# A change to a kernel

A Trainium2 kernel in Tile for eight cores. Each change is traced through the code before it is run; then its result is given, and at the end why.

## The inputs

From the reference program:

~~~python
D_MODEL = 1024
BATCH = 1
SEQ = 2048
DEPTH = 1
HEAD_DIM = 64
D_MIX = D_MODEL
D_RWKV = D_MIX // 2
D_FOX = D_MIX - D_RWKV
H_RWKV = D_RWKV // HEAD_DIM
H_FOX = D_FOX // HEAD_DIM
DECAY_LORA = 64
AAA_LORA = 64
Q_BLOCK = 128
NORM_EPS = 1e-6
GN_EPS = 64e-5
RW_COLS = 3 * D_RWKV + DECAY_LORA + AAA_LORA
FOX_COLS = 3 * D_FOX + H_FOX
GATE_COLS = D_MIX
D_IN_PROJ = RW_COLS + FOX_COLS + GATE_COLS
kernel_name = "hymba_rwkv7_fox_hybrid"
_first_inputs = setup_float32
_narrow_inputs = setup_float32
~~~

The reference program's inputs, by name, type and shape, before any split over the cores:

~~~text
x: bfloat16 [1, 2048, 1024]
norm_g: bfloat16 [1, 1024]
w_in: bfloat16 [1, 1024, 4232]
rw_mu: bfloat16 [1, 1664]
rw_w_up: bfloat16 [1, 64, 512]
rw_w0: bfloat16 [1, 512]
rw_a_up: bfloat16 [1, 64, 512]
rw_a0: bfloat16 [1, 512]
rw_k_k: bfloat16 [1, 512]
rw_k_a: bfloat16 [1, 512]
rw_r_k: bfloat16 [1, 8, 64]
rw_gn_g: bfloat16 [1, 512]
rw_gn_b: bfloat16 [1, 512]
fox_q_g: bfloat16 [1, 64]
fox_k_g: bfloat16 [1, 64]
fox_b_f: bfloat16 [1, 8]
w_out: bfloat16 [1, 1024, 1024]
final_g: bfloat16 [1024]
~~~

## The kernel

This version passes the check below. Parts that the changes do not touch are left out, as marked.

~~~python
import math
from itertools import zip_longest
import numpy as np
import ml_dtypes
import concourse.bass as bass
import concourse.tile as tile
from concourse import mybir
F32 = mybir.dt.float32
BF = mybir.dt.bfloat16
ACT = mybir.ActivationFunctionType
ALU = mybir.AluOpType
AX = mybir.AxisListType
GROUPS = [list(range(8))]
NEG = -1.0e30
def input_shard_spec():
    every = ("core_a", "core_b", "hbm")
    spec = {nm: (None, every) for nm in ("rw_w0", "rw_a0", "rw_k_k", "rw_k_a", "rw_gn_g", "rw_gn_b")}
    spec["rw_r_k"] = (None, every, None)
    spec["rw_w_up"] = (None, None, every)
    spec["rw_a_up"] = (None, None, every)
    return spec
def _constants():
    i = np.arange(128)
    eye = np.eye(128)
    same = (i[:, None] // 64) == (i[None, :] // 64)
    s = (i % 64)[:, None]
    t = np.arange(64)[None, :]
    cols = {}
    cols["ident"] = eye
    cols["mq"] = np.where(i[None, :] > i[:, None], NEG, 0.0)
    cols["mk"] = np.where(i[None, :] < i[:, None], NEG, 0.0)
    cols["ones"] = same * 1.0
    cols["swap"] = np.roll(eye, 64, axis=1)
# ... lines 34 to 38 left out
    def level(row, col, l):
        return ((row >> (l + 1)) == (col >> (l + 1))) & (((row >> l) & 1) == 1) & (((col >> l) & 1) == 0)
# ... lines 41 to 49 left out
def kernel(tc, ins, outs):
    nc = tc.nc
    out = outs[0]
    x = ins["x"]
    w_in = ins["w_in"]
    const_np, where = _constants()
    ncol = const_np.shape[1]
    ctab = nc.inline_tensor(const_np.astype(ml_dtypes.bfloat16), name="ctab")
    ftab_np = np.zeros((128, 144), np.float32)
    ftab_np[0:8, 0:8] = np.triu(np.ones((8, 8)), 1)
    ftab_np[0:8, 8:16] = 1.0
    i128 = np.arange(128)
    ftab_np[:, 16:144] = (i128[:, None] % 64) == (i128[None, :] % 64)
    ftab = nc.inline_tensor(ftab_np, name="ftab")
    WARM = 12
    mtab_np = np.ones((8, 4), np.float32)
    mtab_np[0, 0] = 0.0
    mtab = nc.inline_tensor(mtab_np, name="mtab")
    from contextlib import ExitStack
    with ExitStack() as es:
        cp = es.enter_context(tc.sbuf_pool(name="cp", bufs=1))
# ... lines 71 to 75 left out
        mid = tc.sbuf_pool(name="mid", bufs=1)
        mp_ = mid.__enter__()
        def T2(name):
            return mp_.tile([128, 1024], BF, name=name)
        early = tc.sbuf_pool(name="early", bufs=1)
        ep_ = early.__enter__()
        def PA(shape=(128, 512), dt=F32):
            return pa.tile(list(shape), dt, name="pa_t", tag="pa")
        def SC(shape=(128, 512), dt=F32):
            return psc.tile(list(shape), dt, name="ps_t", tag="ps")
        pid = nc.partition_id()
        idn = cp.tile([128, 128], BF, name="idn")
        consts = cp.tile([128, ncol - 128], BF, name="consts")
        def C(k):
            a, n = where[k]
            return idn[:] if k == "ident" else consts[:, a - 128:a - 128 + n]
        xa = ep_.tile([128, 2, 1024], BF, name="xa")
        xe = ep_.tile([4, 1024], BF, name="xe")
        def load_x(eng, j, q):
            eng.dma_start(out=xa[q * 64:q * 64 + 64, j, :], in_=x[0, bass.ds(pid * 64 + (j * 2 + q) * 512, 64), :])
        def load_xe(eng, b):
            eng.dma_start(out=xe[b:b + 1, :], in_=x[0, bass.ds(pid * 64 + (b * 512 - 1) if b else (pid * 64 + 511) & 511, 1), :])
        ngr = cp.tile([8, 128], BF, name="ngr")
        rows = cp.tile([12, 64], BF, name="rows")
        wl = ep_.tile([128, 8, 136], BF, name="wl")
        wv = w_in[0].rearrange("(k p) c -> p k c", p=128)
        wt = cp.tile([128, 8, 512], BF, name="wt")
        xm = cp.tile([4, 1], F32, name="xm")
        bfv = cp.tile([8, 1], BF, name="bfv")
        nc.scalar.preload_act_table_set("exp_and_others")
        nc.scalar.dma_start(out=idn[:], in_=ctab[:, 0:128])
        nc.sync.dma_start(out=ngr[:], in_=ins["norm_g"][0, :].rearrange("(k p) -> k p", p=128))
        load_x(nc.sync, 0, 0)
        load_x(nc.scalar, 0, 1)
        nc.sync.dma_start(out=wl[:, :, 0:128], in_=wv[:, :, 1536:1664])
        load_x(nc.scalar, 1, 0)
        load_x(nc.sync, 1, 1)
        nc.scalar.dma_start(out=wl[:, :, 128:136], in_=wv[:, :, 3200:3208])
        load_xe(nc.gpsimd, 0)
        load_xe(nc.gpsimd, 1)
        load_xe(nc.gpsimd, 2)
        load_xe(nc.gpsimd, 3)
        nc.sync.dma_start(out=xm[:], in_=mtab[bass.ds(pid, 1), :].rearrange("o (p c) -> (o p) c", c=1))
        nc.sync.dma_start(out=rows[3:5, :], in_=ins["rw_mu"][0, 1536:1664].rearrange("(i c) -> i c", i=2))
        nc.sync.dma_start(out=rows[0:3, :], in_=ins["rw_mu"][0, 0:1536].rearrange("(i c) -> i c", i=3)[:, bass.ds(pid * 64, 64)])
        for n, nm in enumerate(("rw_k_k", "rw_k_a", "rw_r_k", "rw_w0", "rw_a0", "fox_q_g", "fox_k_g")):
            src = ins[nm][0, :, :] if nm == "rw_r_k" else ins[nm][0:1, :]
            (nc.sync if n % 2 else nc.gpsimd).dma_start(out=rows[5 + n:6 + n, :], in_=src)
        nc.sync.dma_start(out=bfv[:], in_=ins["fox_b_f"][0, :].rearrange("(p o) -> p o", o=1))
        offs = [0, 512, 1024, 2688, 3208, 3720, 1664, 2176]
        def load_w(eng, s):
            eng.dma_start(out=wt[:, :, s * 64:s * 64 + 64], in_=wv[:, :, bass.ds(pid * 64 + offs[s], 64)])
        wup = cp.tile([128, 64], BF, name="wup")
        load_w(nc.sync, 1)
        nc.sync.dma_start(out=wup[0:64, :], in_=ins["rw_w_up"][0])
        nc.sync.dma_start(out=wup[64:128, :], in_=ins["rw_a_up"][0])
        load_w(nc.sync, 0)
        load_w(nc.sync, 2)
        nc.sync.dma_start(out=consts[:], in_=ctab[:, 128:])
        ft = cp.tile([128, 144], F32, name="ft")
        gnr = cp.tile([128, 2, 64], BF, name="gnr")
        eps6 = cp.tile([128, 5], F32, name="eps6")
        for i, v in enumerate((1e-6, 64e-5, -0.5, 10.0 * math.log(2.0), 1e-30)):
            nc.vector.memset(eps6[:, i:i + 1], v)
        qa = cp.tile([128, 2048], BF, name="qa")
        ka = cp.tile([128, 2048], BF, name="ka")
        pv = PA((128, 8), BF)
        nc.tensor.transpose(pv[:], ngr[:], C("ident")[0:8, 0:8])
        ng = cp.tile([128, 8], F32, name="ng")
        nc.vector.tensor_copy(ng[:], pv[:])
        ss = cp.tile([128, 3], F32, name="ss")
        rs = cp.tile([128, 3], F32, name="rs")
        rt = cp.tile([128, 3], F32, name="rt")
        own = [ep_.tile([128, 8, 128], BF, name="own%d" % b) for b in range(2)]
        own_l = ep_.tile([128, 2, 2, 64], BF, name="own_l")
        f_own = ep_.tile([8, 2, 2, 64], F32, name="f_own")
        hp = [hpb.tile([128, 8, 8, 128], BF, name="hp%d" % b, tag="hp%d" % b) for b in range(2)]
        hl = hpb.tile([128, 8, 2, 2, 64], BF, name="hl", tag="hl")
        f_all = cp.tile([8, 256], F32, name="f_all")
        bf32 = cp.tile([8, 1], F32, name="bf32")
        vec = cp.tile([128, 9], F32, name="vec")
        omu = cp.tile([128, 4], F32, name="omu")
        V = lambda i: vec[:, i:i + 1]
        he = ep_.tile([128, 8, 4], BF, name="he")
        pes = ep_.tile([128, 4], F32, name="pes")
        def norm_rows(n, src, i):
            sq = wk.tile([128, 1024], BF, name="sq", tag="sq", bufs=1)
            nc.scalar.activation(sq[0:n], src, ACT.Square, accum_out=ss[0:n, i:i + 1])
            nc.vector.tensor_scalar(rt[0:n, i:i + 1], ss[0:n, i:i + 1], 1.0 / 1024, 1e-6, ALU.mult, ALU.add)
            nc.gpsimd.tensor_tensor(rs[0:n, i:i + 1], rt[0:n, i:i + 1], eps6[0:n, 2:3], ALU.pow)
        def own_piece(j):
            norm_rows(128, xa[:, j, :], j)
            nc.vector.tensor_scalar_mul(xa[:, j, :], xa[:, j, :], rs[:, j:j + 1])
            for k0 in (0, 4):
                pt = PA((128, 4, 128), BF)
                for k in range(4):
                    nc.tensor.transpose(pt[:, k, :], xa[:, j, (k0 + k) * 128:(k0 + k + 1) * 128], C("ident"))
                nc.vector.tensor_tensor(own[j][:, k0:k0 + 4, :], pt[:], ng[:, k0:k0 + 4].unsqueeze(2).to_broadcast([128, 4, 128]), ALU.mult)
        low_done = []
        def own_low(j):
            pl = PA((128, 2, 64))
            for k in range(8):
                nc.tensor.matmul(pl[:], wl[:, k, 0:128], own[j][:, k, :], start=(k == 0), stop=(k == 7))
            lm = wk.tile([128, 2, 64], F32, name="lm", tag="lm", bufs=1)
            nc.scalar.activation(lm[:], pl[:], ACT.Copy, scale=omu[:, 3:4])
            nc.vector.scalar_tensor_tensor(lm[:, :, 1:64], pl[:, :, 0:63], V(3), lm[:, :, 1:64], ALU.mult, ALU.add)
            nc.vector.scalar_tensor_tensor(lm[:, :, 0], pes[:, 2 * j:2 * j + 2], V(3), lm[:, :, 0], ALU.mult, ALU.add)
            nc.scalar.activation(own_l[0:64, j], lm[0:64], ACT.Tanh)
            low_done.append(nc.vector.tensor_copy(own_l[64:128, j], lm[64:128]))
        def own_f(j):
            pf = PA((8, 128))
            for k in range(8):
                nc.tensor.matmul(pf[:], wl[:, k, 128:136], own[j][:, k, :], start=(k == 0), stop=(k == 7))
            nc.vector.tensor_scalar_add(f_own[:, j], pf[:].rearrange("p (q t) -> p q t", q=2), bf32[:])
        own_piece(0)
        norm_rows(4, xe[:], 2)
        nc.vector.tensor_mul(rs[0:4, 2:3], rs[0:4, 2:3], xm[:])
        nc.vector.tensor_scalar_mul(xe[:], xe[:], rs[0:4, 2:3])
        own_piece(1)
        pt = PA((128, 8, 4), BF)
        for k in range(8):
            nc.tensor.transpose(pt[:, k, :], xe[:, k * 128:(k + 1) * 128], C("ident")[0:4, 0:4])
        nc.vector.tensor_tensor(he[:], pt[:], ng[:].unsqueeze(2).to_broadcast([128, 8, 4]), ALU.mult)
        pv = PA((128, 12))
        for h in range(2):
            nc.tensor.matmul(pv[h * 64:h * 64 + 64, :], rows[0:12, :], C("ident")[0:12, 0:12], start=True, stop=True)
        nc.vector.tensor_copy(vec[0:64, 3:4], pv[0:64, 3:4])
        nc.vector.tensor_copy(vec[64:128, 3:4], pv[64:128, 4:5])
# ... lines 204 to 207 left out
        for k in range(8):
            nc.tensor.matmul(ple[:], wl[:, k, 0:128], he[:, k, :], start=(k == 0), stop=(k == 7))
        nc.vector.tensor_copy(pes[:], ple[:])
        own_low(0)
        own_low(1)
        nc.vector.tensor_copy(bf32[:], bfv[:])
        own_f(0)
        own_f(1)
        with tc.collective(replica_groups=GROUPS, shared_outs=[h[:] for h in hp] + [hl[:], f_all[:]], sems=4) as cc:
            def send(b):
                return cc.remote_dma_broadcast_einops(
                    hp[b][:].rearrange("p r k t -> p r (k t)"), own[b][:].rearrange("p k t -> p (k t)"),
                    remote_sem=cc.sems[b], repeat="R p c -> S p R c")
            trig = send(0)
            cc.remote_dma_broadcast_einops(
                hl[:].rearrange("p r j q t -> p r (j q t)"), own_l[:].rearrange("p j q t -> p (j q t)"),
                remote_sem=cc.sems[2], repeat="R p c -> S p R c")
            inc = cc.remote_dma_broadcast_einops(f_all[:], f_own[:].rearrange("p j q t -> p (j q t)"), remote_sem=cc.sems[3], rearrange="R S c -> S R c")
            send(1)
            cc.wait_inc(cc.sems[0], 16, acquire=[hp[0][:]])
            cc.wait_inc(cc.sems[2], 16, acquire=[hl[:]])
            cc.wait_inc(cc.sems[3], inc, acquire=[f_all[:]])
            cc.wait_inc(cc.sems[1], 16, acquire=[hp[1][:]])
        with tc.issue_after(low_done[-1].ins):
            load_w(nc.sync, 6)
            load_w(nc.scalar, 7)
            nc.sync.dma_start(out=ft[:], in_=ftab[:])
            load_w(nc.sync, 3)
            load_w(nc.scalar, 4)
            load_w(nc.sync, 5)
            nc.sync.dma_start(out=gnr[:, 0, :], in_=ins["rw_gn_g"][0, :].partition_broadcast(128))
            nc.sync.dma_start(out=gnr[:, 1, :], in_=ins["rw_gn_b"][0, :].partition_broadcast(128))
        hv = cp.tile([128, 9], F32, name="hv")
        nc.vector.tensor_scalar_mul(hv[:], vec[:], 0.5)
        oka = cp.tile([128, 1], F32, name="oka")
        nc.vector.tensor_scalar(oka[:], V(5), -0.5, 1.0, ALU.mult, ALU.add)
        gq = cp.tile([128, 1], F32, name="gq")
        nc.vector.tensor_copy(gq[64:128], pv[64:128, 11:12])
        nc.vector.tensor_scalar_mul(gq[0:64], pv[0:64, 10:11], 0.125)
        nc.vector.memset(qa[64:128, :], 0.0)
        nc.vector.memset(qa[64:67, :], 1.0)
        nc.vector.memset(ka[64:128, :], 0.0)
        nc.vector.memset(ka[64:70, :], 1.0)
        raw, mix = {}, {}
        for nm in ("r", "k", "v"):
            raw[nm] = mp_.tile([128, 2, 514], BF, name="raw_" + nm)
            nc.vector.memset(raw[nm][0:64, 0, 1:2], 0.0)
            mix[nm] = cp.tile([128, 1024], BF, name="mix_" + nm)
        vfs = cp.tile([128, 1024], BF, name="vfs")
        thw = mp_.tile([128, 16, 66], F32, name="thw")
        nc.vector.memset(thw[:, :, 0:2], 0.0)
        rst = mp_.tile([128, 8, 66], BF, name="rst")
# ... lines 260 to 262 left out
        cs = mp_.tile([128, 16, 66], F32, name="cs")
        ep = mp_.tile([128, 16, 66], BF, name="ep")
        em = mp_.tile([128, 16, 64], BF, name="em")
        ar = cp.tile([128, 2, 16, 64], BF, name="ar")
        nb = cp.tile([128, 16, 64], BF, name="nb")
        kt = cp.tile([128, 16, 64], BF, name="kt")
        rp = cp.tile([128, 16, 64], BF, name="rp")
        ect = cp.tile([128, 16], F32, name="ect")
        kp = cp.tile([128, 1024], BF, name="kp")
        rh = cp.tile([128, 16, 2, 64], BF, name="rh")
        nbt = cp.tile([128, 16, 64], BF, name="nbt")
        ktt = cp.tile([128, 16, 64], BF, name="ktt")
        vt = cp.tile([128, 16, 64], BF, name="vt")
        va = cp.tile([128, 16, 65], BF, name="va")
        nc.vector.memset(va[:, :, 64:65], 2.0)
        am = cp.tile([128, 16, 4, 64], BF, name="am")
        wu = cp.tile([128, 16, 2, 64], BF, name="wu")
        rpr = cp.tile([128, 16, 64], BF, name="rpr")
        pt_ = cp.tile([128, 16, 2, 64], BF, name="pt_")
        qq = cp.tile([128, 16, 64], BF, name="qq")
        H = cp.tile([128, 32, 64], BF, name="H")
        one8 = mp_.tile([8, 4, 64], F32, name="one8")
        nc.vector.memset(one8[:], 1.0)
        nc.vector.memset(one8[:, :, 0:1], 0.0)
        cex = cp.tile([8, 8], F32, name="cex")
        nc.vector.memset(cex[:], 0.0)
        with tc.issue_after(low_done[-1].ins):
            nc.gpsimd.memset(pt_[:], 0.0)
            nc.gpsimd.memset(H[:], 0.0)
        zt = cp.tile([128, 128], BF, name="zt")
        nc.vector.memset(zt[:], 0.0)
        lam = 0.5 * math.exp(-0.5)
        def proj2(s, j):
            p = PA()
            for k in range(8):
                for h in range(2):
                    nc.tensor.matmul(p[h * 64:h * 64 + 64, :], wt[:, k, s * 64:s * 64 + 64], hp[j][:, :, k, h * 64:h * 64 + 64], start=(k == 0), stop=(k == 7))
            return p
        qk = {}
        def projqk(b):
            p = SC()
            q = b % 2
            for k in range(8):
                nc.tensor.matmul(p[:], wt[:, k, 384:512], hp[b // 2][:, :, k, q * 64:q * 64 + 64], start=(k == 0), stop=(k == 7))
            s2 = wk.tile([128, 512], BF, name="s2", tag="b2")
            nc.scalar.activation(s2[:], p[:], ACT.Square)
            qk[b] = p, s2
        def qknorm(b):
            p, s2 = qk[b]
            pn = PA()
            nc.tensor.matmul(pn[:], C("ones"), s2[:], start=True, stop=True)
            ms = wk.tile([128, 512], F32, name="ms", tag="f4", bufs=4)
            nc.scalar.activation(ms[:], pn[:], ACT.Ln, scale=1.0 / 64, bias=eps6[:, 0:1])
            rn = wk.tile([128, 512], F32, name="rn", tag="f4", bufs=4)
            nc.scalar.activation(rn[:], ms[:], ACT.Exp, scale=-0.5)
            bs = slice(b * 512, (b + 1) * 512)
            nc.vector.scalar_tensor_tensor(qa[0:64, bs], p[0:64, :], gq[0:64], rn[0:64, :], ALU.mult, ALU.mult)
            nc.vector.scalar_tensor_tensor(ka[0:64, bs], p[64:128, :], gq[64:128], rn[64:128, :], ALU.mult, ALU.mult)
        def projraw(nm, s, j):
            p = proj2(s, j)
            rw_ = raw[nm]
            nc.scalar.copy(rw_[:, j, 2:514], p[:])
            ms_ = mix[nm][:, j * 512:(j + 1) * 512]
            nc.vector.tensor_scalar_mul(ms_, rw_[:, j, 2:514], omu[:, s:s + 1])
            nc.vector.tensor_copy(rw_[64:128, j, 1:2], rw_[0:64, j, 513:514])
            if j:
                nc.vector.tensor_copy(rw_[0:64, 1, 1:2], rw_[64:128, 0, 513:514])
            nc.vector.scalar_tensor_tensor(ms_, rw_[:, j, 1:513], V(s), ms_, ALU.mult, ALU.add)
        def projv(j):
            p = proj2(3, j)
            nc.scalar.copy(vfs[:, j * 512:(j + 1) * 512], p[:])
        def wa(b):
# ... lines 335 to 337 left out
            thb = wk.tile([128, 512], F32, name="thb", tag="f4", bufs=4)
# ... lines 339 to 347 left out
        def decays(j):
            js = slice(j * 8, j * 8 + 8)
            nc.scalar.activation(ep[:, js], cs[:, js], ACT.Exp, scale=-lam)
            nc.scalar.activation(em[:, js], cs[:, js, 2:66], ACT.Exp, scale=lam)
        HT = lambda name: wk.tile([128, 512], BF, name=name, tag=name, bufs=1)
        half_ = {}
        c3 = lambda a: a.rearrange("p (c t) -> p c t", t=64)
        def kkprep(j):
            kkr = HT("kkr")
            k2 = HT("k2")
            nc.vector.tensor_scalar_mul(kkr[:], mix["k"][:, j * 512:(j + 1) * 512], V(4))
            nc.vector.tensor_mul(k2[:], kkr[:], kkr[:])
            half_[j] = kkr, k2
            kf = HT("kf")
            nc.vector.tensor_scalar(kf[:], tha[:, j * 512:(j + 1) * 512], hv[:, 5:6], oka[:], ALU.mult, ALU.add)
            nc.gpsimd.tensor_mul(kp[:, j * 512:(j + 1) * 512], mix["k"][:, j * 512:(j + 1) * 512], kf[:])
        def kknorm(j):
            kkr, k2 = half_[j]
            pn = PA()
            nc.tensor.matmul(pn[:], C("ones"), k2[:], start=True, stop=True)
            km = wk.tile([128, 512], F32, name="km", tag="f4", bufs=4)
            nc.scalar.activation(km[:], pn[:], ACT.Ln, scale=float(2 ** 20), bias=eps6[:, 4:5])
            kn = wk.tile([128, 512], F32, name="kn", tag="f4", bufs=4)
            nc.scalar.activation(kn[:], km[:], ACT.Exp, scale=-0.5, bias=eps6[:, 3:4])
            na = HT("na")
            nc.vector.tensor_scalar(na[:], tha[:, j * 512:(j + 1) * 512], -0.5, -0.5, ALU.mult, ALU.add)
            kk = HT("kk")
            nc.vector.scalar_tensor_tensor(kk[:], kn[:], 1e12, kkr[:], ALU.min, ALU.mult)
            js = slice(j * 8, j * 8 + 8)
            bs = slice(j * 512, (j + 1) * 512)
            nc.vector.tensor_mul(ar[:, 0, js], c3(kk[:]), ep[:, js, 1:65])
            nb0 = HT("nb0")
            nc.vector.tensor_mul(nb0[:], kk[:], na[:])
            nc.vector.tensor_mul(nb[:, js], c3(nb0[:]), em[:, js])
            nc.vector.tensor_mul(ar[:, 1, js], c3(mix["r"][:, bs]), ep[:, js, 2:66])
            nc.vector.tensor_mul(kt[:, js], c3(kp[:, bs]), em[:, js])
            for h in range(2):
                T0 = j * 8 + h * 4
                for par in range(2):
                    nc.gpsimd.tensor_copy(rp[par * 64:par * 64 + 64, T0:T0 + 4, :], ar[h * 64:h * 64 + 64, 1, j * 8 + par:j * 8 + 8:2, :])
                    q = 1 - par
                    nc.gpsimd.tensor_copy(ect[q * 64:q * 64 + 64, T0:T0 + 4], ep[h * 64:h * 64 + 64, j * 8 + par:j * 8 + 8:2, 65])
        half = lambda d: d.rearrange("p (h m) c -> p m h c", h=2)
        def tok(j, src, dst, eng):
            p = PA((128, 4, 128), BF)
            for m in range(4):
                nc.tensor.transpose(p[:, m, :], src(j * 4 + m), C("ident"))
            eng(half(dst[:, j * 8:j * 8 + 8]), p[:].rearrange("p m (h c) -> p m h c", h=2))
        flat = lambda a: (lambda m: a[:, 2 * m:2 * m + 2, :].rearrange("p c t -> p (c t)"))
        plain = lambda a: (lambda m: a[:, m * 128:(m + 1) * 128])
        def tok_vt(j):
            p = PA((128, 4, 128))
            for m in range(4):
                nc.tensor.matmul(p[:, m, :], plain(mix["v"])(j * 4 + m), C("center"), start=True, stop=True)
            nc.scalar.copy(half(vt[:, j * 8:j * 8 + 8]), p[:].rearrange("p m (h c) -> p m h c", h=2))
        def tok_va(j):
            tok(j, plain(vfs), va[:, :, 0:64], nc.scalar.copy)
        def tok_rh(j):
            tok(j, flat(ar[:, 0]), rh[:, :, 0, :], nc.scalar.copy)
        def tok_nb(j):
            tok(j, flat(nb), nbt[:], nc.scalar.copy)
        def tok_kt(j):
            tok(j, flat(kt), ktt[:], nc.scalar.copy)
        fa = mp_.tile([8, 256], F32, name="fa")
        dd = fa[:].rearrange("p (b t) -> p b t", b=4)
        fb = mp_.tile([8, 256], F32, name="fb")
        fc = mp_.tile([8, 4, 64], F32, name="fc")
        dp = mp_.tile([8, 3, 256], BF, name="dp")
        off = cp.tile([8, 4], F32, name="off")
        lastdma = []
        def fgate_a():
            nc.scalar.activation(fa[:], f_all[:], ACT.Abs)
            nc.scalar.activation(fa[:], fa[:], ACT.Exp, scale=-1.0)
            nc.scalar.activation(fa[:], fa[:], ACT.Ln, bias=1.0)
            nc.gpsimd.tensor_scalar_min(fb[:], f_all[:], 0.0)
            nc.gpsimd.tensor_sub(fb[:], fa[:], fb[:])
            nc.vector.tensor_tensor_scan(fc[:].rearrange("p b t -> p (b t)"), one8[:].rearrange("p b t -> p (b t)"), fb[:], 0.0, ALU.mult, ALU.add)
            nc.vector.tensor_copy(cex[:, 4:8], fc[:, :, 63])
            for b in range(3):
                nc.vector.tensor_add(cex[:, b + 1:b + 2], cex[:, b:b + 1], cex[:, 4 + b:5 + b])
        def fgate_b():
            pc = PA((8, 4))
            nc.tensor.matmul(pc[:], ft[0:8, 0:8], cex[:, 4:8], start=True, stop=False)
            nc.tensor.matmul(pc[:], ft[0:8, 8:16], cex[:, 0:4], start=False, stop=True)
            nc.vector.tensor_copy(off[:], pc[:])
            nc.gpsimd.tensor_add(dd, fc[:], off[:].unsqueeze(2).to_broadcast([8, 4, 64]))
            ddf = fa[:]
            for i in range(3):
                nc.gpsimd.tensor_copy(dp[:, i, :], ddf)
                if i < 2:
                    nc.gpsimd.tensor_sub(ddf, ddf, dp[:, i, :])
            for i in range(3):
                for b in range(4):
                    lastdma.append(nc.sync.dma_start(
                        out=ka[64 + i:65 + i, b * 512:(b + 1) * 512].rearrange("o (r t) -> o r t", t=64),
                        in_=dp[:, i, b * 64:(b + 1) * 64]))
        def chunks(T):
            j, h, m = T // 8, (T % 8) // 4, T % 4
            for par in range(2):
                yield par, j * 8 + 2 * m + par, slice(h * 64, h * 64 + 64), slice(par * 64, par * 64 + 64)
        m4 = C("m4").rearrange("p (g t) -> p g t", t=64)
        b8 = lambda k: C(k).unsqueeze(1).to_broadcast([128, 8, 64])
        def group(g):
            gs = slice(g * 8, g * 8 + 8)
            for n, T0 in enumerate(range(g * 8, g * 8 + 8, 2)):
# ... lines 453 to 458 left out
                if n % 2:
                    at = wk.tile([128, 2, 4, 64], BF, name="at", tag="at", bufs=1)
# ... lines 461 to 465 left out
            A = wk.tile([128, 8, 64], BF, name="A", tag="tm")
# ... lines 467 to 472 left out
            X = wk.tile([128, 8, 64], BF, name="X", tag="X", bufs=4)
            XT = wk.tile([128, 8, 64], BF, name="XT", tag="XT", bufs=4)
            nc.vector.tensor_tensor(X[:], A[:], b8("eye2"), ALU.add)
            cts = {}
            for l in range(1, 6):
                ct = wk.tile([128, 8, 64], BF, name="ct%d" % l, tag="ct%d" % l, bufs=2)
                eng = nc.vector if l < 3 else nc.gpsimd
                eng.tensor_tensor(ct[:], am[:, gs, 0, :], b8("lt%d" % l), ALU.mult)
                cts[l] = ct
                if l == 1:
                    tm = wk.tile([128, 8, 64], BF, name="tm", tag="tm")
# ... lines 484 to 487 left out
            for i in range(8):
                T = g * 8 + i
# ... lines 490 to 492 left out
            for l in range(1, 6):
# ... lines 494 to 499 left out
                Z = wk.tile([128, 8, 64], BF, name="Z", tag="Z")
# ... lines 501 to 506 left out
                if l < 5:
# ... lines 508 to 513 left out
                    Xn = wk.tile([128, 8, 64], BF, name="Xn", tag="X", bufs=4)
                    nc.scalar.copy(Xn[:], p1[:])
                    X = Xn
                XTn = wk.tile([128, 8, 64], BF, name="XTn", tag="XT", bufs=4)
                nc.vector.tensor_tensor(XTn[:], p2[:], XT[:], ALU.add)
                XT = XTn
            yield
            for i0 in range(0, 8, 4):
                p = PA((128, 4, 2, 64))
                for i in range(4):
                    T = g * 8 + i0 + i
# ... lines 525 to 529 left out
            for i in range(8):
                T = g * 8 + i
                for par, c, hsl, psl in chunks(T):
                    nc.tensor.matmul(p[psl, i, :], wu[psl, T, 0, :], nbt[psl, T, :], start=True, stop=True)
            for par in range(2):
                psl = slice(par * 64, par * 64 + 64)
                nc.vector.tensor_tensor(pt_[psl, gs, 1 - par, :], p[psl], C("eye2")[psl].unsqueeze(1).to_broadcast([64, 8, 64]), ALU.add)
            p = PA((128, 8, 64))
            for i in range(8):
                T = g * 8 + i
                for par, c, hsl, psl in chunks(T):
                    nc.tensor.matmul(p[psl, i, :], nbt[psl, T, :], wu[psl, T, 1, :], start=True, stop=False)
                    nc.tensor.matmul(p[psl, i, :], ktt[psl, T, :], vt[psl, T, :], start=False, stop=True)
            nc.scalar.copy(qq[:, gs], p[:])
            p = PA((128, 8, 64))
            for i in range(8):
                T = g * 8 + i
                for par, c, hsl, psl in chunks(T):
                    nc.tensor.matmul(p[psl, i, :], wu[psl, T, 0, :], am[psl, T, 1, :], start=True, stop=True)
            nc.vector.tensor_tensor(rpr[:, gs], p[:], rp[:, gs], ALU.add)
        E_ = mybir.EngineType
        man = tc.manual_schedule(engines={E_.PE, E_.Activation, E_.DVE})
        man.__enter__()
        warm = PA()
        for i in range(WARM):
            nc.tensor.matmul(warm[:], C("ident"), own[1][:, 0:4, :], start=True, stop=True)
        G0, G1_ = group(0), group(1)
        projraw("k", 1, 0)
        wa(0)
# ... lines 559 to 579 left out
        next(G1_)
        tok_rh(0)
        next(G0)
        next(G1_)
# ... lines 584 to 589 left out
        next(G1_)
        tok_nb(0)
        next(G0)
        next(G1_)
        tok_kt(0)
        next(G0)
        tok_vt(1)
# ... lines 597 to 611 left out
        projqk(3)
        next(G0, None)
        next(G1_)
        qknorm(3)
        next(G0, None)
        next(G1_)
        nc.scalar.preload_act_table_set("exp_and_others")
        man.__exit__(None, None, None)
        early.__exit__(None, None, None)
        mid.__exit__(None, None, None)
        lp = es.enter_context(tc.sbuf_pool(name="late", bufs=1, reuse_waits="tile"))
        yt = lp.tile([128, 16, 128], BF, name="yt")
        sgt = lp.tile([128, 16, 128], BF, name="sgt")
        G1 = lp.tile([128, 16, 64], BF, name="G1")
        B1 = lp.tile([128, 16, 64], BF, name="B1")
        bon = lp.tile([128, 16], F32, name="bon")
        rkp = lp.tile([128, 1024], BF, name="rkp")
        vb = lp.tile([128, 16, 64], BF, name="vb")
        gp = [lp.tile([128, 4, 128], BF, name="gp%d" % i) for i in range(2)]
        for g_ in gp:
            nc.gpsimd.memset(g_[:], 0.0)
            nc.gpsimd.memset(g_[:, :, 0:3], 1.0)
        man = tc.manual_schedule(engines={mybir.EngineType.PE})
        man.__enter__()
        def chain():
            for cg in range(31):
                T, par = cg // 2, cg % 2
                q = 1 - par
                qsl = slice(q * 64, q * 64 + 64)
                p = PA((128, 64))
                nc.tensor.matmul(p[:], C("swap"), qq[:, T, :], start=True, stop=(cg == 0))
                if cg:
                    nc.tensor.matmul(p[:], pt_[:, T, :, :], H[:, cg, :], start=False, stop=True)
                nc.scalar.activation(H[qsl, cg + 1, :], p[qsl, :], ACT.Copy, scale=ect[qsl, T:T + 1])
                yield
        def bonus():
            nc.gpsimd.tensor_mul(rkp[:], mix["r"][:], kp[:])
            nc.gpsimd.tensor_scalar(rkp[:], rkp[:], V(6), None, ALU.mult)
            p = SC((128, 8, 128), BF)
            for m in range(8):
                nc.tensor.transpose(p[:, m, :], mix["v"][:, m * 128:(m + 1) * 128], C("ident"))
            for j in range(2):
                nc.scalar.copy(half(vb[:, j * 8:j * 8 + 8]), p[:, j * 4:j * 4 + 4].rearrange("p m (h c) -> p m h c", h=2))
            pb = SC((128, 8, 2))
            for m in range(8):
                nc.tensor.matmul(pb[:, m, :], rkp[:, m * 128:(m + 1) * 128], C("ones")[:, 0:128:64], start=True, stop=True)
            nc.vector.tensor_scalar_mul(
                bon[:].rearrange("p (j h m) -> p j m h", j=2, h=2), pb[:].rearrange("p (j m) h -> p j m h", j=2), 0.5)
        nc.vector.tensor_scalar_mul(gnr[:], gnr[:], 0.5)
        def gates(b):
            p = PA((128, 4, 128))
            q, j = b % 2, b // 2
            for i in range(4):
                if i:
                    yield
                for k in range(8):
                    for e in range(2):
                        nc.tensor.matmul(p[e * 64:e * 64 + 64, i, :], hp[j][:, 2 * i + e, k, q * 64:q * 64 + 64], wt[:, k, 256:384], start=(k == 0), stop=(k == 7))
            th = wk.tile([128, 4, 128], F32, name="th", tag="f4", bufs=4)
            nc.scalar.activation(th[:], p[:], ACT.Tanh, scale=0.5)
            bs = slice(b * 4, b * 4 + 4)
            nc.vector.scalar_tensor_tensor(sgt[:, bs, :], th[:], 1.0, p[:], ALU.add, ALU.mult)
            nc.gpsimd.tensor_tensor(G1[:, bs], sgt[:, bs, 0:64], gnr[:, 0, :].unsqueeze(1).to_broadcast([128, 4, 64]), ALU.mult)
            t1 = wk.tile([128, 4, 64], F32, name="tb", tag="tb", bufs=1)
            nc.gpsimd.tensor_tensor(t1[:], vb[:, bs], bon[:, bs].unsqueeze(2).to_broadcast([128, 4, 64]), ALU.mult)
            nc.gpsimd.tensor_tensor(t1[:], t1[:], gnr[:, 1, :].unsqueeze(1).to_broadcast([128, 4, 64]), ALU.add)
            nc.gpsimd.tensor_tensor(B1[:, bs], t1[:], sgt[:, bs, 0:64], ALU.mult)
        def fox_max(G):
            mp = wk.tile([128, 4, 4], F32, name="mp", tag="mp")
            if G < 3:
                nc.vector.memset(mp[:], NEG)
            for i4 in range(4):
                i = G * 4 + i4
                for kb in range(G + 1):
                    n = 512 if kb < G else (i4 + 1) * 128
                    p = psc.tile([128, 512], F32, name="ps_t", tag="ps")
                    nc.tensor.matmul(p[:, :n], qa[:, i * 128:(i + 1) * 128], ka[:, kb * 512:kb * 512 + n], start=True, stop=(kb < G))
                    if kb == G:
                        nc.tensor.matmul(p[:, n - 128:n], C("ident"), C("mq"), start=False, stop=True)
                    nc.vector.reduce_max(mp[:, i4, kb:kb + 1], p[:, :n], AX.X)
                    yield
            gm = wk.tile([128, 4], F32, name="gm", tag="gm")
            nc.vector.tensor_reduce(gm[:], mp[:], AX.X, ALU.max, negate=True)
            g_ = gp[G % 2]
            for i in range(3):
                nc.vector.tensor_copy(g_[:, :, 3 + i], gm[:])
                if i < 2:
                    nc.vector.tensor_sub(gm[:], gm[:], g_[:, :, 3 + i])
            yield
            p = psc.tile([128, 512], F32, name="pg_t", tag="ps")
            for i4 in range(4):
                nc.tensor.matmul(p[:, i4 * 128:(i4 + 1) * 128], g_[:, i4, :], C("ident"), start=True, stop=True)
            nc.vector.tensor_copy(qa[64:70, G * 512:(G + 1) * 512], p[0:6, :])
        def fox_out(G):
            acc = po.tile([128, 4, 65], F32, name="po_t", tag="po")
            nj = 4 * G + 4
            nc.tensor.matmul(acc[:], zt[:], va[:, 0:4, :], start=True, stop=False)
            es_ = {}
            LAG = 2
            for j in range(nj + LAG):
                if j < nj:
                    q0 = max(0, j - 4 * G) * 128
                    p = PA() if G else SC()
                    diag = j >= 4 * G
                    nc.tensor.matmul(p[:, q0:512], ka[:, j * 128:(j + 1) * 128], qa[:, G * 512 + q0:(G + 1) * 512], start=True, stop=not diag)
                    if diag:
                        nc.tensor.matmul(p[:, q0:q0 + 128], C("ident"), C("mk"), start=False, stop=True)
                    e = wk.tile([128, 512], BF, name="e", tag="e", bufs=4)
                    nc.scalar.activation(e[:, q0:512], p[:, q0:512], ACT.Exp)
                    es_[j] = e
                jj = j - LAG
                if jj >= 0:
                    e = es_.pop(jj)
                    for i4 in range(max(0, jj - 4 * G), 4):
                        nc.tensor.matmul(acc[:, i4, :], e[:, i4 * 128:(i4 + 1) * 128], va[:, jj, :], start=False, stop=(jj == nj - 1 and i4 == 3))
                if j < nj + LAG - 1:
                    yield
            rl = wk.tile([128, 4, 1], F32, name="rl", tag="rl")
            nc.vector.reciprocal(rl[:], acc[:, :, 64:65])
            gs = slice(G * 4, G * 4 + 4)
            ob = lp.tile([128, 4, 64], BF, name="ob%d" % G)
            obs[G] = ob
            nc.vector.tensor_tensor(ob[:], acc[:, :, 0:64], rl[:].to_broadcast([128, 4, 64]), ALU.mult)
        obs = {}
        def fox_gate(G):
            gs = slice(G * 4, G * 4 + 4)
            nc.vector.tensor_tensor(yt[:, gs, 64:128], obs[G][:], sgt[:, gs, 64:128], ALU.mult)
        def rw_out(b):
            bs = slice(b * 4, b * 4 + 4)
            p = PA((128, 4, 64))
            for i in range(4):
                T = b * 4 + i
                for par in range(2):
                    psl = slice(par * 64, par * 64 + 64)
                    o = p[psl, i, :]
                    nc.tensor.matmul(o, am[psl, T, 3, :], vt[psl, T, :], start=True, stop=False)
                    nc.tensor.matmul(o, am[psl, T, 1, :], wu[psl, T, 1, :], start=False, stop=False)
                    nc.tensor.matmul(o, rpr[psl, T, :], H[psl, 2 * T + par, :], start=False, stop=True)
            y2 = wk.tile([128, 4, 64], F32, name="y2", tag="y2")
            nc.scalar.activation(y2[:], p[:], ACT.Square)
            vr = wk.tile([128, 4, 1], F32, name="vr", tag="vr")
            nc.vector.tensor_reduce(vr[:, :, 0], y2[:], AX.X, ALU.add)
            nc.vector.tensor_scalar(vr[:], vr[:], 1.0 / 64, 64e-5, ALU.mult, ALU.add)
            nc.gpsimd.tensor_tensor(vr[:], vr[:], eps6[:, 2:3].unsqueeze(1).to_broadcast([128, 4, 1]), ALU.pow)
            yn = wk.tile([128, 4, 64], BF, name="yn", tag="yn")
            nc.vector.tensor_tensor(yn[:], p[:], vr[:].to_broadcast([128, 4, 64]), ALU.mult)
            nc.vector.tensor_tensor(yn[:], yn[:], G1[:, bs], ALU.mult)
            nc.vector.tensor_tensor(yt[:, bs, 0:64], yn[:], B1[:, bs], ALU.add)
        wo = lp.tile([128, 8, 1024], BF, name="wo")
        xr = lp.tile([128, 4, 512], BF, name="xr")
        fg = lp.tile([128, 512], BF, name="fg")
        with tc.issue_after(lastdma[-1].ins):
            nc.sync.dma_start(out=wo[0:64], in_=ins["w_out"][0, 0:512, :].rearrange("(r p) d -> p r d", p=64))
            nc.sync.dma_start(out=wo[64:128], in_=ins["w_out"][0, 512:1024, :].rearrange("(r p) d -> p r d", p=64))
            for d in range(2):
                ds = slice(d * 64, d * 64 + 64)
                nc.sync.dma_start(out=xr[ds], in_=x[0].rearrange("(b n) c -> n b c", b=4)[bass.ds(pid * 64, 64), :, d * 512:(d + 1) * 512])
                nc.sync.dma_start(out=fg[ds, :], in_=ins["final_g"][d * 512:(d + 1) * 512].partition_broadcast(64))
        og = {}
        ya_all = hpb.tile([128, 4, 8, 64], BF, name="ya_all", tag="hl")
        yas = [ya_all[:, b] for b in range(4)]
        tcc = []
        def tailA(b):
            p = PA((128, 4, 128), BF)
            for i in range(4):
                nc.tensor.transpose(p[:, i, :], yt[:, b * 4 + i, :], C("ident"))
            yo = wk.tile([128, 8, 64], BF, name="yo", tag="yo")
            nc.vector.tensor_copy(yo[:].rearrange("p s t -> p (s t)"), p[:].rearrange("p i t -> p (i t)"))
            cc = tcc[0]
            inc = cc.remote_dma_broadcast_einops(yas[b], yo[:], remote_sem=cc.sems[b], rearrange="R p S t -> S p R t")
            cc.wait_inc(cc.sems[b], inc, acquire=[yas[b]])
        def tailB(b):
            ya = yas[b]
            p = PA()
            for r in range(8):
                for d in range(2):
                    nc.tensor.matmul(p[d * 64:d * 64 + 64, :], ya[:, r, :], wo[:, r, d * 512:(d + 1) * 512], start=(r == 0), stop=(r == 7))
            res = wk.tile([128, 512], F32, name="res", tag="f4", bufs=4)
            nc.vector.tensor_tensor(res[:], p[:], xr[:, b, :], ALU.add)
            sq = wk.tile([128, 1024], BF, name="sq", tag="sq", bufs=1)
            fs = wk.tile([128, 1], F32, name="fs", tag="fs")
            nc.scalar.activation(sq[:, 0:512], res[:], ACT.Square, accum_out=fs[:])
            tst[b] = (res, fs)
        tst = {}
        def tailC(b):
            res, fs = tst[b]
            pf = PA((128, 1))
            nc.tensor.matmul(pf[:], ft[:, 16:144], fs[:], start=True, stop=True)
            fr = wk.tile([128, 1], F32, name="fr", tag="fr")
            nc.vector.tensor_scalar(fr[:], pf[:], 1.0 / 1024, 1e-6, ALU.mult, ALU.add)
            nc.gpsimd.tensor_tensor(fr[:], fr[:], eps6[:, 2:3], ALU.pow)
            oo = wk.tile([128, 512], BF, name="oo", tag="b2")
            nc.vector.scalar_tensor_tensor(oo[:], res[:], fr[:], fg[:], ALU.mult, ALU.mult)
            o = og[b]
            cc = tcc[0]
            inc = cc.remote_dma_broadcast_einops(o, oo[:], remote_sem=cc.sems[4 + b], repeat="R p c -> S p R c")
            cc.wait_inc(cc.sems[4 + b], inc, acquire=[o])
            for d in range(2):
                (nc.sync if d else nc.scalar).dma_start(
                    out=out[0, b * 512:(b + 1) * 512, d * 512:(d + 1) * 512].rearrange("(r t) c -> t r c", r=8), in_=o[d * 64:d * 64 + 64])
        def open_tail():
            for h in range(2):
                t = hpb.tile([128, 8, 8, 128], BF, name="og%d" % h, tag="hp%d" % h)
                v = t[:].rearrange("p r k t -> p (r k t)")
                for e in range(2):
                    og[2 * h + e] = v[:, e * 4096:(e + 1) * 4096].rearrange("p (r c) -> p r c", r=8)
            cm = tc.collective(replica_groups=GROUPS, shared_outs=[ya_all[:]] + [og[b] for b in range(4)], sems=8)
            tcc.append(es.enter_context(cm))
        def run(gen):
            for _ in gen:
                pass
        def steps(gen, n):
            for _ in range(n):
                next(gen, None)
        ch, m0, o0, m1, m2, o1 = chain(), fox_max(0), fox_out(0), fox_max(1), fox_max(2), fox_out(1)
        gt = [gates(b) for b in range(4)]
        units = [lambda: tok_rh(1), lambda: projv(0), lambda: bonus(), lambda: run(gt[0]), lambda: tok_nb(1), lambda: run(gt[1]), lambda: tok_kt(1),
                 lambda: steps(m0, 2), lambda: projv(1), lambda: steps(m0, 2), lambda: tok_va(0), lambda: run(m0), lambda: tok_va(1),
                 lambda: run(gt[2]), lambda: steps(o0, 3), lambda: run(o0), lambda: run(gt[3])]
        for n, u in enumerate(units):
            if n % 2 == 0 or n > 9:
                next(G1_, None)
            steps(ch, 1)
            u()
        run(G1_)
        for i in range(4):
            steps(ch, 1)
            steps(m1, 2)
        steps(ch, 1)
        steps(m2, 1)
        run(m1)
        for i in range(13):
            steps(ch, 1)
            steps(m2, 1)
            if i >= 2:
                steps(o1, 1)
        run(ch)
        run(m2)
        run(o1)
        m3, o2 = fox_max(3), fox_out(2)
        steps(m3, 2)
        rw_out(0)
        steps(m3, 1)
        rw_out(1)
        steps(m3, 2)
        fox_gate(0)
        fox_gate(1)
        steps(m3, 1)
        open_tail()
        steps(o2, 2)
        steps(m3, 2)
        tailA(0)
        tailA(1)
        for i in range(8):
            steps(m3, 1)
            steps(o2, 1)
        steps(m3, 1)
        tailB(0)
        steps(o2, 2)
        run(m3)
        tailB(1)
        steps(o2, 1)
        tailC(0)
        rw_out(2)
        run(o2)
        fox_gate(2)
        rw_out(3)
        tailC(1)
        o3 = fox_out(3)
        steps(o3, 2)
        tailA(2)
        steps(o3, 9)
        tailB(2)
        steps(o3, 3)
        tailC(2)
        run(o3)
        fox_gate(3)
        tailA(3)
        tailB(3)
        tailC(3)
        man.__exit__(None, None, None)
~~~

## The check

Each version is built for the chip and then run in the instruction-level simulator with its race detector on. The run must end, and the outputs must be finite and agree with the reference within bounds. A version can fail by a data race, a semaphore race, a deadlock, NaN or inf, wrong values, a read of memory that it has not written, or a refusal by the build. The simulator fills memory that was never written with NaN and refuses most reads of bytes that still belong to an earlier tile. Tile gives a tile its slot at its first write; tiles of one tag take their slots in the order in which the code first writes them, while other ready work may be reordered; a deadlock over slots is found when the kernel is built.

## Change 1, to the kernel above

~~~diff
--- before.py
+++ after.py
@@ -84,6 +84,9 @@
         def SC(shape=(128, 512), dt=F32):
             return psc.tile(list(shape), dt, name="ps_t", tag="ps")
         pid = nc.partition_id()
+        E_ = mybir.EngineType
+        man0 = tc.manual_schedule(engines={E_.PE, E_.Activation, E_.DVE, E_.Pool, E_.SP})
+        man0.__enter__()
         idn = cp.tile([128, 128], BF, name="idn")
         consts = cp.tile([128, ncol - 128], BF, name="consts")
         def C(k):
@@ -115,23 +118,22 @@
         load_xe(nc.gpsimd, 1)
         load_xe(nc.gpsimd, 2)
         load_xe(nc.gpsimd, 3)
-        nc.sync.dma_start(out=xm[:], in_=mtab[bass.ds(pid, 1), :].rearrange("o (p c) -> (o p) c", c=1))
         nc.sync.dma_start(out=rows[3:5, :], in_=ins["rw_mu"][0, 1536:1664].rearrange("(i c) -> i c", i=2))
         nc.sync.dma_start(out=rows[0:3, :], in_=ins["rw_mu"][0, 0:1536].rearrange("(i c) -> i c", i=3)[:, bass.ds(pid * 64, 64)])
+        nc.sync.dma_start(out=xm[:], in_=mtab[bass.ds(pid, 1), :].rearrange("o (p c) -> (o p) c", c=1))
         for n, nm in enumerate(("rw_k_k", "rw_k_a", "rw_r_k", "rw_w0", "rw_a0", "fox_q_g", "fox_k_g")):
             src = ins[nm][0, :, :] if nm == "rw_r_k" else ins[nm][0:1, :]
             (nc.sync if n % 2 else nc.gpsimd).dma_start(out=rows[5 + n:6 + n, :], in_=src)
-        nc.sync.dma_start(out=bfv[:], in_=ins["fox_b_f"][0, :].rearrange("(p o) -> p o", o=1))
         offs = [0, 512, 1024, 2688, 3208, 3720, 1664, 2176]
         def load_w(eng, s):
             eng.dma_start(out=wt[:, :, s * 64:s * 64 + 64], in_=wv[:, :, bass.ds(pid * 64 + offs[s], 64)])
         wup = cp.tile([128, 64], BF, name="wup")
         load_w(nc.sync, 1)
+        load_w(nc.sync, 0)
+        load_w(nc.sync, 2)
         nc.sync.dma_start(out=wup[0:64, :], in_=ins["rw_w_up"][0])
         nc.sync.dma_start(out=wup[64:128, :], in_=ins["rw_a_up"][0])
-        load_w(nc.sync, 0)
-        load_w(nc.sync, 2)
-        nc.sync.dma_start(out=consts[:], in_=ctab[:, 128:])
+        nc.sync.dma_start(out=bfv[:], in_=ins["fox_b_f"][0, :].rearrange("(p o) -> p o", o=1))
         ft = cp.tile([128, 144], F32, name="ft")
         gnr = cp.tile([128, 2, 64], BF, name="gnr")
         eps6 = cp.tile([128, 5], F32, name="eps6")
@@ -139,6 +141,9 @@
             nc.vector.memset(eps6[:, i:i + 1], v)
         qa = cp.tile([128, 2048], BF, name="qa")
         ka = cp.tile([128, 2048], BF, name="ka")
+        nc.vector.memset(qa[64:128, :], 0.0)
+        nc.vector.memset(ka[64:128, :], 0.0)
+        nc.vector.memset(qa[64:67, :], 1.0)
         pv = PA((128, 8), BF)
         nc.tensor.transpose(pv[:], ngr[:], C("ident")[0:8, 0:8])
         ng = cp.tile([128, 8], F32, name="ng")
@@ -164,7 +169,6 @@
             nc.vector.tensor_scalar(rt[0:n, i:i + 1], ss[0:n, i:i + 1], 1.0 / 1024, 1e-6, ALU.mult, ALU.add)
             nc.gpsimd.tensor_tensor(rs[0:n, i:i + 1], rt[0:n, i:i + 1], eps6[0:n, 2:3], ALU.pow)
         def own_piece(j):
-            norm_rows(128, xa[:, j, :], j)
             nc.vector.tensor_scalar_mul(xa[:, j, :], xa[:, j, :], rs[:, j:j + 1])
             for k0 in (0, 4):
                 pt = PA((128, 4, 128), BF)
@@ -187,11 +191,14 @@
             for k in range(8):
                 nc.tensor.matmul(pf[:], wl[:, k, 128:136], own[j][:, k, :], start=(k == 0), stop=(k == 7))
             nc.vector.tensor_scalar_add(f_own[:, j], pf[:].rearrange("p (q t) -> p q t", q=2), bf32[:])
+        norm_rows(128, xa[:, 0, :], 0)
         own_piece(0)
         norm_rows(4, xe[:], 2)
+        norm_rows(128, xa[:, 1, :], 1)
         nc.vector.tensor_mul(rs[0:4, 2:3], rs[0:4, 2:3], xm[:])
         nc.vector.tensor_scalar_mul(xe[:], xe[:], rs[0:4, 2:3])
         own_piece(1)
+        nc.scalar.dma_start(out=consts[:], in_=ctab[:, 128:])
         pt = PA((128, 8, 4), BF)
         for k in range(8):
             nc.tensor.transpose(pt[:, k, :], xe[:, k * 128:(k + 1) * 128], C("ident")[0:4, 0:4])
@@ -213,12 +220,24 @@
         nc.vector.tensor_copy(bf32[:], bfv[:])
         own_f(0)
         own_f(1)
+        load_w(nc.scalar, 6)
+        load_w(nc.scalar, 7)
+        load_w(nc.scalar, 3)
+        load_w(nc.scalar, 4)
+        load_w(nc.scalar, 5)
+        nc.scalar.dma_start(out=ft[:], in_=ftab[:])
+        nc.scalar.dma_start(out=gnr[:, 0, :], in_=ins["rw_gn_g"][0, :].partition_broadcast(128))
+        nc.scalar.dma_start(out=gnr[:, 1, :], in_=ins["rw_gn_b"][0, :].partition_broadcast(128))
+        pt_ = cp.tile([128, 16, 2, 64], BF, name="pt_")
+        H = cp.tile([128, 32, 64], BF, name="H")
         with tc.collective(replica_groups=GROUPS, shared_outs=[h[:] for h in hp] + [hl[:], f_all[:]], sems=4) as cc:
             def send(b):
                 return cc.remote_dma_broadcast_einops(
                     hp[b][:].rearrange("p r k t -> p r (k t)"), own[b][:].rearrange("p k t -> p (k t)"),
                     remote_sem=cc.sems[b], repeat="R p c -> S p R c")
-            trig = send(0)
+            send(0)
+            nc.gpsimd.memset(pt_[:], 0.0)
+            nc.gpsimd.memset(H[:], 0.0)
             cc.remote_dma_broadcast_einops(
                 hl[:].rearrange("p r j q t -> p r (j q t)"), own_l[:].rearrange("p j q t -> p (j q t)"),
                 remote_sem=cc.sems[2], repeat="R p c -> S p R c")
@@ -228,15 +247,6 @@
             cc.wait_inc(cc.sems[2], 16, acquire=[hl[:]])
             cc.wait_inc(cc.sems[3], inc, acquire=[f_all[:]])
             cc.wait_inc(cc.sems[1], 16, acquire=[hp[1][:]])
-        with tc.issue_after(low_done[-1].ins):
-            load_w(nc.sync, 6)
-            load_w(nc.scalar, 7)
-            nc.sync.dma_start(out=ft[:], in_=ftab[:])
-            load_w(nc.sync, 3)
-            load_w(nc.scalar, 4)
-            load_w(nc.sync, 5)
-            nc.sync.dma_start(out=gnr[:, 0, :], in_=ins["rw_gn_g"][0, :].partition_broadcast(128))
-            nc.sync.dma_start(out=gnr[:, 1, :], in_=ins["rw_gn_b"][0, :].partition_broadcast(128))
         hv = cp.tile([128, 9], F32, name="hv")
         nc.vector.tensor_scalar_mul(hv[:], vec[:], 0.5)
         oka = cp.tile([128, 1], F32, name="oka")
@@ -244,9 +254,6 @@
         gq = cp.tile([128, 1], F32, name="gq")
         nc.vector.tensor_copy(gq[64:128], pv[64:128, 11:12])
         nc.vector.tensor_scalar_mul(gq[0:64], pv[0:64, 10:11], 0.125)
-        nc.vector.memset(qa[64:128, :], 0.0)
-        nc.vector.memset(qa[64:67, :], 1.0)
-        nc.vector.memset(ka[64:128, :], 0.0)
         nc.vector.memset(ka[64:70, :], 1.0)
         raw, mix = {}, {}
         for nm in ("r", "k", "v"):
@@ -278,17 +285,12 @@
         am = cp.tile([128, 16, 4, 64], BF, name="am")
         wu = cp.tile([128, 16, 2, 64], BF, name="wu")
         rpr = cp.tile([128, 16, 64], BF, name="rpr")
-        pt_ = cp.tile([128, 16, 2, 64], BF, name="pt_")
         qq = cp.tile([128, 16, 64], BF, name="qq")
-        H = cp.tile([128, 32, 64], BF, name="H")
         one8 = mp_.tile([8, 4, 64], F32, name="one8")
         nc.vector.memset(one8[:], 1.0)
         nc.vector.memset(one8[:, :, 0:1], 0.0)
         cex = cp.tile([8, 8], F32, name="cex")
         nc.vector.memset(cex[:], 0.0)
-        with tc.issue_after(low_done[-1].ins):
-            nc.gpsimd.memset(pt_[:], 0.0)
-            nc.gpsimd.memset(H[:], 0.0)
         zt = cp.tile([128, 128], BF, name="zt")
         nc.vector.memset(zt[:], 0.0)
         lam = 0.5 * math.exp(-0.5)
@@ -360,7 +362,7 @@
             half_[j] = kkr, k2
             kf = HT("kf")
             nc.vector.tensor_scalar(kf[:], tha[:, j * 512:(j + 1) * 512], hv[:, 5:6], oka[:], ALU.mult, ALU.add)
-            nc.gpsimd.tensor_mul(kp[:, j * 512:(j + 1) * 512], mix["k"][:, j * 512:(j + 1) * 512], kf[:])
+            nc.vector.tensor_mul(kp[:, j * 512:(j + 1) * 512], mix["k"][:, j * 512:(j + 1) * 512], kf[:])
         def kknorm(j):
             kkr, k2 = half_[j]
             pn = PA()
@@ -547,7 +549,7 @@
                 for par, c, hsl, psl in chunks(T):
                     nc.tensor.matmul(p[psl, i, :], wu[psl, T, 0, :], am[psl, T, 1, :], start=True, stop=True)
             nc.vector.tensor_tensor(rpr[:, gs], p[:], rp[:, gs], ALU.add)
-        E_ = mybir.EngineType
+        man0.__exit__(None, None, None)
         man = tc.manual_schedule(engines={E_.PE, E_.Activation, E_.DVE})
         man.__enter__()
         warm = PA()
@@ -825,29 +827,35 @@
                 next(gen, None)
         ch, m0, o0, m1, m2, o1 = chain(), fox_max(0), fox_out(0), fox_max(1), fox_max(2), fox_out(1)
         gt = [gates(b) for b in range(4)]
-        units = [lambda: tok_rh(1), lambda: projv(0), lambda: bonus(), lambda: run(gt[0]), lambda: tok_nb(1), lambda: run(gt[1]), lambda: tok_kt(1),
-                 lambda: steps(m0, 2), lambda: projv(1), lambda: steps(m0, 2), lambda: tok_va(0), lambda: run(m0), lambda: tok_va(1),
-                 lambda: run(gt[2]), lambda: steps(o0, 3), lambda: run(o0), lambda: run(gt[3])]
+        units = [lambda: tok_rh(1), lambda: steps(m0, 2), lambda: projv(0), lambda: steps(m0, 3), lambda: run(gt[0]), lambda: tok_nb(1), lambda: run(m0), lambda: tok_kt(1),
+                 lambda: run(gt[1]), lambda: tok_va(0), lambda: steps(m1, 2), lambda: steps(o0, 2), lambda: steps(m1, 2), lambda: steps(o0, 2), lambda: steps(m1, 2), lambda: run(o0),
+                 lambda: steps(m1, 2)]
         for n, u in enumerate(units):
             if n % 2 == 0 or n > 9:
                 next(G1_, None)
             steps(ch, 1)
             u()
         run(G1_)
-        for i in range(4):
-            steps(ch, 1)
-            steps(m1, 2)
+        steps(m1, 1)
         steps(ch, 1)
+        projv(1)
+        steps(ch, 1)
+        run(gt[2])
+        run(m1)
+        steps(ch, 1)
+        tok_va(1)
         steps(m2, 1)
-        run(m1)
+        steps(ch, 1)
+        bonus()
         for i in range(13):
             steps(ch, 1)
             steps(m2, 1)
             if i >= 2:
                 steps(o1, 1)
         run(ch)
+        run(o1)
+        run(gt[3])
         run(m2)
-        run(o1)
         m3, o2 = fox_max(3), fox_out(2)
         steps(m3, 2)
         rw_out(0)
@@ -856,20 +864,21 @@
         steps(m3, 2)
         fox_gate(0)
         fox_gate(1)
-        steps(m3, 1)
         open_tail()
+        for i in range(3):
+            steps(m3, 1)
+            steps(o2, 1)
+        tailA(0)
+        tailA(1)
+        for i in range(7):
+            steps(m3, 1)
+            steps(o2, 1)
+        steps(m3, 2)
+        tailB(0)
         steps(o2, 2)
         steps(m3, 2)
-        tailA(0)
-        tailA(1)
-        for i in range(8):
-            steps(m3, 1)
-            steps(o2, 1)
-        steps(m3, 1)
-        tailB(0)
-        steps(o2, 2)
+        tailB(1)
         run(m3)
-        tailB(1)
         steps(o2, 1)
         tailC(0)
         rw_out(2)
~~~

### Trace

1. The diff in order.
- Hunk 1: `man0` covers PE, Activation, DVE, Pool and SP, and `E_` is defined early.
- Hunk 2: the `xm`, `bfv`, `wup` and `load_w` DMAs are reordered, and the `consts` load leaves this place.
- Hunk 3: three memsets of `qa` and `ka` move up.
- Hunks 4 and 5: `norm_rows` leaves `own_piece` and is called explicitly; `consts` is loaded from the scalar queue after `own_piece(1)`.
- Hunk 6: weight slots 3 to 7, `ft` and `gnr` load on the scalar queue before the collective; `pt_` and `H` are created there, and their memsets follow `send(0)`.
- Hunks 7 to 9: the old copies of these lines are removed.
- Hunk 10: `kp` is written by `nc.vector`.
- Hunk 11: `man0` exits just before `man` enters.
- Hunk 12: `units` is reordered. `projv(1)`, `run(gt[2])`, `run(gt[3])`, `tok_va(1)` and `bonus()` move behind the list.
- Hunk 13: the interleaving of `m3`, `o2` and the tail changes.

2. Hunks 1 and 11. Can the fixed order hang the front part? On Pool the order is `load_xe`, the `rows` loads, the three `pow` operations, the sends with the two memsets, then the waits. All four sends stand in the code before `cc.wait_inc(cc.sems[0], 16, ...)`, so no core waits for that count before it has sent. `pow` reads `eps6[:, 2:3]`, which DVE writes ahead of its own reads of `rs`. No printed cycle appears.

3. Hunk 2. Is `rows[0:12]` complete before the PE reads it? Rows 0:3, 3:5 and 5 to 11 are still each written by a DMA above the `pv` matmul. `xm` is written before `tensor_mul(rs[0:4, 2:3], ..., xm[:])`, and `bfv` before `bf32`. Every load survives, with only its place changed, and for `consts` its queue too.

4. Hunks 3 and 8. The final constants of `qa` are zeros in 64:128, then ones in 64:67. For `ka` they are zeros, then `memset(ka[64:70, :], 1.0)`, which stays late. `fgate_b` overwrites rows 64 to 66 of `ka` later, and `fox_max` writes `qa[64:70]` later. The last value at each byte is unchanged.

5. Hunks 4 and 5. `own_piece(0)` reads `rs[:, 0:1]`, written by `norm_rows(128, xa[:, 0, :], 0)` just above. `own_piece(1)` reads column 1, written by the call after the `xe` one. Column 2 is used on rows 0:4 after its `pow`. Does anything read `consts` before its load? `C("ident")` returns `idn`, and the transposes use that. The first printed reads of `consts` proper are in `qknorm`, `kknorm`, `group` and the like, all after the load. Lines 204 to 207 come after it as well.

6. Hunks 6, 7 and 9. `wt` slots 3 to 7 are read by `projqk`, `proj2(3, j)` and `gates`, all later in the code. `ft` is read by `fgate_b` and `tailC`, `gnr` by the DVE scaling and by `gates`. `pt_` and `H` are named before use, and their zeros precede the writes in `group` and `chain`. The removed `issue_after` blocks carried no data edges; data edges come from tile accesses. `trig` has no other printed use.

7. Hunk 10. `kp` on DVE: two SBUF bf16 inputs and an SBUF bf16 output, all starting at partition 0. This is an ordinary two-input operation.

8. Hunk 12, generators first. `m0` (G=0) yields 4 times in its loop and once after `gm`: 2 + 3 = 5, then `run(m0)` at index 6 writes `qa[64:70, 0:512]`. `o0` first advances at index 11, after that. `va` for blocks 0 to 7 comes from `tok_va(0)` at index 9, whose source `vfs` first half comes from `projv(0)` at index 2. `m1` has 4·2 + 1 = 9 yields: 2+2+2+2 in the list, 1 after it, then `run(m1)`. `o1` starts after that. `chain` has 31 steps: 17 + 4 + 13 covers it. `o2` needs `va` blocks 8 to 11, and `tok_va(1)` follows `projv(1)`. These hold.

9. Hunk 12, `gates`. What does it read besides matmul results? `nc.gpsimd.tensor_tensor(t1[:], vb[:, bs], bon[:, bs].unsqueeze(2)...)`. Who writes `vb` and `bon`? Only `bonus()`: `nc.scalar.copy(half(vb[:, j * 8:j * 8 + 8]), ...)` for j = 0, 1, and `nc.vector.tensor_scalar_mul(bon[:]..., pb..., 0.5)`. Both are `lp` tiles with no memset; only `gp` is set after creation.

10. Order in the old list: `bonus()` at index 2, `run(gt[0])` at 3. Order in the new one: `run(gt[0])` at index 4, `run(gt[1])` at 8, then after the loop `projv(1)`, `run(gt[2])`, `run(m1)`, `tok_va(1)`, and only then `bonus()`. So b=0 reads `vb[:, 0:4]` and `bon[:, 0:4]`, b=1 reads 4:8 and b=2 reads 8:12, all before any writer has been traced. Only b=3, run after `run(o1)`, reads 12:16 after `bonus`.

11. Could the scheduler put `bonus` ahead? The reads are traced first, so the dependency between them is write-after-read: `bonus` must come after the gate reads. Reordering cannot supply the values. Does `gates` defer this read? The generator yields only between its four matmul blocks, and `run(gt[0])` drains it to the `B1` line at once. `gates` is not edited by any hunk.

12. How does it show? A tile gets its slot at its first write, so at the time of the `gates(0)` read `vb` and `bon` have no written bytes, and `lp` lies in space that `early` and `mid` used. The read is of never-written memory, or of bytes that belong to earlier tiles. NaN reaching `B1` and `yt` would be the downstream effect, but the read itself is met first.

13. Hunk 13. `open_tail` precedes `tailA(0)`, and `fox_gate(0)` and `fox_gate(1)` precede both. `m3` has 4·4 + 1 = 17 yields: 2+1+2 before, then 3+7+2+2 = 14, 19 in all, so it ends earlier and `run(m3)` is empty. `o2` has 13 yields, and 3+7+2+1 = 13, with `run(o2)` closing it before `fox_gate(2)`. No fault there.

14. Weighing. The reads of `vb` and `bon` in `gates(0)` ahead of `bonus()` occur on every schedule and come before any output. Nothing in the front part shows an earlier certain failure. The forecast is a refusal of a read of unwritten memory, with NaN as a less likely label.

Verdict before the run: it reads memory that it has not written, or goes out of bounds (chance of passing: 3 in 100).

### Result

The version read memory that it had not written, or went out of bounds.

~~~text
concourse.bass_interp.WorkerFailure: Worker process crashed during simulation: 1 (exit code 1), 2 (exit code 1), 3 (exit code 1), 4 (exit code 1), 5 (exit code 1), 6 (exit code 1), 7 (exit code 1), 8 (exit code 1)
Worker 1 raised RuntimeError: Attempt to read data for sbuf tensor vb_1523 (id: 166) accessed memory that's potentially conflicting with
- cs_367 (line 270, id: 59)
(The other workers' errors are in this exception's `raised`, and on stderr.)
~~~

## Trying a fix

Steps 9 to 12 found this fault. `vb_1523` (id 166) is the unwritten `vb` that `gates(0)` reads; `cs_367` (line 270, id 59) is the `mid` tile whose bytes it still covers. `bonus()` must precede `run(gt[0])`; sharing that unit keeps the `G1_` and `ch` steps in place.

~~~diff
--- before.py
+++ after.py
@@ -828,5 +828,5 @@
         ch, m0, o0, m1, m2, o1 = chain(), fox_max(0), fox_out(0), fox_max(1), fox_max(2), fox_out(1)
         gt = [gates(b) for b in range(4)]
-        units = [lambda: tok_rh(1), lambda: steps(m0, 2), lambda: projv(0), lambda: steps(m0, 3), lambda: run(gt[0]), lambda: tok_nb(1), lambda: run(m0), lambda: tok_kt(1),
+        units = [lambda: tok_rh(1), lambda: steps(m0, 2), lambda: projv(0), lambda: steps(m0, 3), lambda: (bonus(), run(gt[0])), lambda: tok_nb(1), lambda: run(m0), lambda: tok_kt(1),
                  lambda: run(gt[1]), lambda: tok_va(0), lambda: steps(m1, 2), lambda: steps(o0, 2), lambda: steps(m1, 2), lambda: steps(o0, 2), lambda: steps(m1, 2), lambda: run(o0),
                  lambda: steps(m1, 2)]
@@ -847,5 +847,4 @@
         steps(m2, 1)
         steps(ch, 1)
-        bonus()
         for i in range(13):
             steps(ch, 1)
~~~

`vb` and `bon` are written once, before all four `gates` reads. `bonus` needs `mix`, `kp` and constants, all made in the front part. Seventeen units remain, so `tok_nb(1)` and `tok_kt(1)` keep their places against `G1_`. `bonus` takes its two `ps` tiles between steps of `m0`, whose own scores are already reduced. The remaining risk is a fault in the later interleaving that the crash hid; the counts there show none. Chance of passing: 88 in 100.

The patched version passed the check.

The pass confirms that writing `vb` and `bon` ahead of `run(gt[0])` is enough, and that the later interleaving hid no second fault; a chip was not tried. The patch cures the fault. It gives up the late place that the change gave `bonus()`, and keeps the rest. A call of `bonus()` just before the `units` loop would also put the writer first; that place was not run.

## Why change 1 failed

Tile takes its dependencies from the order of the code, so a write that stands after a read waits for that read and cannot feed it. In the kernel before the change, `lambda: bonus()` stood directly before `lambda: run(gt[0])` in `units`, and that place alone put the one writer of both tiles ahead of all four `gates` calls.

On a chip (not run) the code gives `B1` whatever bytes lie there, so `yt` would be wrong for three of the four blocks; the checker is not merely objecting.

The trace in hindsight. The forecast was right, and steps 9 to 12 reached the cause. The result settles step 12's doubt: the bytes still belonged to an earlier tile.

Step 2 is false in ending the Pool order with "then the waits": `cc.wait_inc` by default executes nothing and holds no engine, and later accesses of the buffers in `acquire=` wait for the count. The pass of the patched version bears out step 14's finding that the front part shows no certain failure.

To carry over. When a change moves calls in a hand-ordered list of work units, list for each moved unit the tiles that it writes, and check that every read that needs those values still comes after it in the code, because Tile takes its dependencies in that order.
